# A change to a kernel

A Trainium2 kernel in Tile. Each change is traced through the code before it is run; then its result is given, and at the end why.

## The inputs

From the reference program:

~~~python
D_MODEL = 1024
BATCH = 1
SEQ = 2048
DEPTH = 2
CTX_LEN = 256
GRID_W = 64
Q_BLOCK = 128
ROPE_THETA = 10000.0
EPS = 1e-6
MLA_HEADS = 6
MLA_Q_RANK = 256
MLA_KV_RANK = 128
MLA_NOPE = 64
MLA_ROPE = 32
MLA_V = 64
MLA_WIDTH = MLA_HEADS * MLA_V
GQA_HEADS = 6
GQA_KV_HEADS = 2
GQA_HEAD_DIM = 64
GQA_WIDTH = GQA_HEADS * GQA_HEAD_DIM
CONV_CH = 256
CONV_K = 31
MIX_WIDTH = MLA_WIDTH + GQA_WIDTH + CONV_CH
L_MLA_KV = 0
L_MLA_KR = L_MLA_KV + MLA_KV_RANK
L_GQA_K = L_MLA_KR + MLA_ROPE
L_GQA_V = L_GQA_K + GQA_KV_HEADS * GQA_HEAD_DIM
KV_COLS = L_GQA_V + GQA_KV_HEADS * GQA_HEAD_DIM
OFF_MLA_Q = 0
OFF_KV = OFF_MLA_Q + MLA_Q_RANK
OFF_GQA_Q = OFF_KV + KV_COLS
OFF_CONV = OFF_GQA_Q + GQA_WIDTH
OFF_GATE = OFF_CONV + 2 * CONV_CH
IN_COLS = OFF_GATE + MIX_WIDTH
kernel_name = "hybrid_mla_gqa_conformer_dit"
_drawn_inputs = setup_inputs
def setup_inputs(seed: int = 0) -> dict:
    key = jax.random.key(seed)
    ks = jax.random.split(key, 24)
    f32 = jnp.float32
    nrm = lambda k, shape, s: jax.random.normal(k, shape, f32) * s
    L, D = DEPTH, D_MODEL
    return {
        'x': nrm(ks[0], (BATCH, SEQ, D), 1.0),
        'c': nrm(ks[1], (BATCH, D), 1.0),
        'ctx': nrm(ks[2], (BATCH, CTX_LEN, D), 1.0),
        'c_ctx': nrm(ks[3], (D,), 1.0),
        'norm_w': 1.0 + nrm(ks[4], (L, D), 0.05),
        'w_mod': nrm(ks[5], (L, D, 3 * D), 0.5 * D ** -0.5),
        'b_mod': nrm(ks[6], (L, 3 * D), 0.02),
        'w_in': nrm(ks[7], (L, D, IN_COLS), D ** -0.5),
        'mla_q_norm': 1.0 + nrm(ks[8], (L, MLA_Q_RANK), 0.05),
        'mla_w_uq': nrm(ks[9], (L, MLA_Q_RANK, MLA_HEADS * (MLA_NOPE + MLA_ROPE)), MLA_Q_RANK ** -0.5),
        'mla_kv_norm': 1.0 + nrm(ks[10], (L, MLA_KV_RANK), 0.05),
        'mla_w_ukv': nrm(ks[11], (L, MLA_KV_RANK, MLA_HEADS * (MLA_NOPE + MLA_V)), MLA_KV_RANK ** -0.5),
        'gqa_q_norm': 1.0 + nrm(ks[12], (L, GQA_HEAD_DIM), 0.05),
        'gqa_k_norm': 1.0 + nrm(ks[13], (L, GQA_HEAD_DIM), 0.05),
        'conv_dw_w': nrm(ks[14], (L, CONV_K, CONV_CH), CONV_K ** -0.5),
        'conv_dw_b': nrm(ks[15], (L, CONV_CH), 0.02),
        'conv_ln_w': 1.0 + nrm(ks[16], (L, CONV_CH), 0.05),
        'conv_ln_b': nrm(ks[17], (L, CONV_CH), 0.02),
        'conv_pw_w': nrm(ks[18], (L, CONV_CH, CONV_CH), CONV_CH ** -0.5),
        'conv_pw_b': nrm(ks[19], (L, CONV_CH), 0.02),
        'w_out': nrm(ks[20], (L, MIX_WIDTH, D), MIX_WIDTH ** -0.5),
        'final_norm_w': 1.0 + nrm(ks[21], (D,), 0.05),
    }
def setup_inputs(seed=0):
    import zlib
    import numpy as np
    out = dict(_drawn_inputs(seed))
    spreads = {}
    factors = {'ctx': 8.0,
     'c_ctx': 7.48,
     'norm_w': 8.0,
     'b_mod': 6.087,
     'mla_q_norm': 8.0,
     'mla_w_uq': 4.122,
     'mla_kv_norm': 8.0,
     'gqa_q_norm': 8.0,
     'gqa_k_norm': 8.0,
     'conv_dw_b': 8.0,
     'conv_ln_w': 8.0,
     'conv_ln_b': 8.0,
     'conv_pw_b': 8.0}
    for name, (base, spread) in spreads.items():
        noise = np.random.default_rng([zlib.crc32(name.encode()), seed]).standard_normal(out[name].shape)
        drawn = base * np.exp(spread * noise) if base else spread * noise
        out[name] = __import__('jax').numpy.asarray(drawn.astype(out[name].dtype))
    for name, factor in factors.items():
        out[name] = (out[name] * factor).astype(out[name].dtype)
    return out
~~~

## The kernel

This version passes the check below. Parts that the changes do not touch are left out, as marked.

~~~python
from collections import defaultdict
from contextlib import ExitStack
from types import SimpleNamespace
import concourse.bass as bass
import concourse.tile as tile
from concourse import mybir
from concourse._compat import with_exitstack
F32 = mybir.dt.float32
F32R = mybir.dt.float32r
AF = mybir.ActivationFunctionType
ALU = mybir.AluOpType
AX = mybir.AxisListType
PSUM = bass.MemoryType.PSUM
DRAM = bass.MemoryType.DRAM
SEQ, NCTX, D, DEPTH = 2048, 256, 1024, 2
NTOK = SEQ + NCTX
NT = NTOK // 128
NK = NTOK // 2
NQ = 5
CH = [(0, 512), (512, 512), (1024, 512), (1536, 512), (2048, 256)]
EPS = 1e-6
KD = D // 128
MH, GH = 6, 6
MQ = 96
KCONV = 31
HALO = KCONV // 2
NPAR = 3 * KD + DEPTH * (24 + KD + 2 + 3 + 2 * KCONV + 8)
NSIDE = 7
NSLOT = 16
NSLOTR = 7
CLIM = 3000
DEPTH0 = 8
HAS0 = 2
XV0, XV = range(KD), range(KD)
KEEP1 = True
AFTW = True
NMM = 2
LANES, LANES_P = 2, 3
TILES = ["a0", "g0", "a1", "g1", "ckv", "gk", "gv", "gate0", "kr", "ql0", "ql1", "gq0", "gate1", "gate2", "gq1",
         "gate3", "gq2", "gate4", "gate5", "gate6", "gate7"]
CTX_LAST = ("ckv", "kr", "gk", "gv")
FULL = [t for t in TILES if t != "kr"]
HEADS = list(range(MH, MH + GH)) + list(range(MH))
INF = float("inf")
MARGIN = 1000.0
def r32(ap):
    return ap.bitcast(F32R)
def key(ap):
    n = ap.tensor.name
    return (n, ap.offset % 8192 // 512) if n.startswith("big") else n
class Clock:
    COST = {"ACT": (100, 0.832), "DVE": (70, 1.042), "POOL": (150, 2.105)}
    SEM = 250
    LAG = {("ACT", "PE"): 300, ("DVE", "PE"): 280, ("POOL", "PE"): 230, ("PE", "ACT"): 197, ("DVE", "ACT"): 135,
           ("POOL", "ACT"): 100, ("ACT", "ACT"): 148, ("ACT", "DVE"): 150, ("PE", "DVE"): 196, ("DVE", "DVE"): 134,
           ("POOL", "DVE"): 130, ("ACT", "POOL"): 175, ("DVE", "POOL"): 155, ("POOL", "POOL"): 102}
    OWN_TABLE, TABLE_LOAD = (AF.Exp, AF.Silu, AF.Sigmoid, AF.Abs_reciprocal_sqrt), 1300
    def __init__(self):
        self.t = dict.fromkeys(("PE", "ACT", "DVE", "POOL", "SP", "HW", "DMA"), 0.0)
        self.w, self.r, self.by, self.reader = {}, {}, {}, {}
        self.pending = defaultdict(int)
        self.table = None
    @property
    def now(self):
        return self.t["PE"]
    def readable(self, ap):
        n = key(ap)
        return INF if self.pending[n] else self.w.get(n, 0.0) + (self.SEM if n in self.by else 0.0)
    def writable(self, ap):
        n = key(ap)
        return max(self.w.get(n, 0.0), self.r.get(n, 0.0)) + (self.SEM if n in self.by else 0.0)
    def note(self, eng, outs, ins, end):
        for a in outs:
# ... lines 74 to 77 left out
            else:
                self.by.pop(n, None)
        for a in ins:
            n = key(a)
# ... lines 82 to 84 left out
    def start(self, eng, outs, ins):
        t = self.t[eng]
        for a in ins:
            n = key(a)
            t = max(t, self.w.get(n, 0.0) + self.LAG.get((self.by.get(n), eng), 0))
        for a in outs:
            n = key(a)
            for end, e in ((self.w.get(n, 0.0), self.by.get(n)), (self.r.get(n, 0.0), self.reader.get(n))):
                if e != eng:
                    t = max(t, end + self.LAG.get((e, eng), 0))
        return t
    def issue(self, eng, op, kw):
        outs = [kw["out"]]
        ins = [v for k, v in kw.items() if k != "out" and isinstance(v, bass.AP)]
        assert not any(self.pending[key(a)] for a in ins), "read before its load"
        start = self.start(eng, outs, ins)
        if eng == "PE":
# ... lines 102 to 105 left out
        else:
            fixed, rate = self.COST[eng]
            big = [a for a in ins if a.free_size() > 8]
            if eng == "DVE" and not any(a.space == PSUM for a in big):
                start = max(start, self.t["POOL"])
            if kw.get("func") in self.OWN_TABLE and kw["func"] != self.table:
# ... lines 112 to 114 left out
            if op == "scalar_tensor_tensor":
                end += 50
            if eng == "DVE" and not any(a.space == PSUM for a in big):
                self.t["POOL"] = end
        self.t[eng] = end
        self.note(eng, outs, ins, end)
    def dma(self, out, in_):
        start = max(self.t["SP"], self.readable(in_), self.writable(out))
        self.t["SP"] = start
        self.t["HW"] = max(self.t["HW"], start) + 520
        self.t["DMA"] = max(self.t["DMA"], self.t["HW"]) + max(in_.nbytes(), out.nbytes()) / 360
        self.note(None, [out], [in_], self.t["DMA"] + 1900)
class Engine:
    def __init__(self, clock, name, eng):
        self.clock, self.name, self.eng = clock, name, eng
    def __getattr__(self, op):
        f = getattr(self.eng, op)
        def issue(**kw):
            self.clock.issue(self.name, op, kw)
            return f(**kw)
        return issue
class Slots:
    def __init__(self, clock, tiles):
        self.clock = clock
        self.free = list(tiles)
        self.by_name = {key(t): t for t in tiles}
    def extend(self, tiles):
        self.free += tiles
        self.by_name.update((key(t), t) for t in tiles)
    def when(self, n):
        if len(self.free) < n:
            return INF
        return sorted(self.clock.writable(t) for t in self.free)[n - 1]
    def has(self, n):
        return self.when(n) <= self.clock.now
    def take(self, n=1, leave=0):
        yield lambda: self.when(n + leave)
        self.free.sort(key=self.clock.writable)
        got, self.free = self.free[:n], self.free[n:]
        return got if n > 1 else got[0]
    def give(self, *aps):
        for a in aps:
            t = self.by_name[key(a)]
            assert not any(t is f for f in self.free)
            self.free.append(t)
class Sched:
    def __init__(self, clock, queue):
        self.clock, self.queue = clock, queue
        self.tasks, self.loads, self.stores = [], [], []
        self.slack = 0.0
    def add(self, prio, gen, lim=INF):
        self.tasks.append([prio, gen, None, lim])
        self.tasks.sort(key=lambda t: t[0])
    def load(self, out, in_):
        self.clock.pending[key(out)] += 1
        self.loads.append((out, in_, None))
    def store(self, out, in_, done=None):
        self.clock.pending[key(out)] += 1
        self.stores.append((out, in_, done))
    def when(self, cond):
        if cond is None:
            return 0.0
        if isinstance(cond, (list, tuple)):
            return max((self.when(c) for c in cond), default=0.0)
        if callable(cond):
            return cond()
        return self.clock.readable(cond) + (0.0 if key(cond) in self.clock.by else self.slack)
    def ready(self, task):
        w = self.when(task[2])
        if w == INF or task[3] == INF:
            return w
        return max(w, max(self.clock.t[e] for e in ("ACT", "DVE", "POOL")) - task[3])
    def flush(self):
        c = self.clock
        moved = False
        for q, ahead in ((self.loads, 8000), (self.stores, 4000)):
            i = 0
            while i < len(q):
                if max(c.t["HW"], c.t["DMA"]) > c.now + ahead:
                    break
                out, in_, done = q[i]
                if max(c.readable(in_), c.writable(out) if q is self.loads else 0.0) > c.now:
                    i += 1
                    continue
                q.pop(i)
                self.queue.dma_start(out=out, in_=in_)
                c.dma(out, in_)
                c.pending[key(out)] -= 1
                if done:
                    done()
                moved = True
        return moved
    def poll(self):
        moved = self.flush()
        for task in list(self.tasks):
            while self.ready(task) <= self.clock.now:
                moved = True
                try:
                    task[2] = next(task[1])
                except StopIteration:
                    self.tasks.remove(task)
                    break
                if task[2] is None:
                    break
        return moved
    def run(self, until=None):
        c = self.clock
        while not until() if until else self.tasks or self.loads or self.stores:
            if self.poll():
                continue
            times = [self.ready(t) for t in self.tasks]
            for q, ahead in ((self.loads, 8000), (self.stores, 4000)):
                times += [max(c.readable(i), c.writable(o) if q is self.loads else 0.0,
                              c.t["HW"] - ahead, c.t["DMA"] - ahead) for o, i, _ in q]
            c.t["PE"] = max(c.t["PE"] + 1, min(times))
            assert c.t["PE"] < INF, "stuck"
def runner(q, open_):
    while q or open_[0]:
        yield lambda: 0.0 if q or not open_[0] else INF
        if q:
            yield from q.pop(0)
@with_exitstack
def hybrid_dit(ctx: ExitStack, tc: tile.TileContext, I: dict, out: bass.AP):
    nc = tc.nc
    clk = Clock()
    V, A, G, T = (Engine(clk, n, e) for n, e in
                  (("DVE", nc.vector), ("ACT", nc.scalar), ("POOL", nc.gpsimd), ("PE", nc.tensor)))
    S = nc.sync
    ctx.enter_context(tc.manual_schedule())
    const = ctx.enter_context(tc.tile_pool(name="const", bufs=1))
    dram = ctx.enter_context(tc.tile_pool(name="dram", bufs=1, space=DRAM))
    ident = const.tile([128, 128], F32, name="ident")
    S.dma_start(out=ident, in_=I["ident"])
    ones_f = const.tile([128, 128], F32, name="ones_f")
    nc.vector.memset(ones_f, 1.0)
    ones_r = r32(ones_f)
    blk = const.tile([128, 128], F32, name="blk")
    nc.vector.memset(blk, 0.0)
    nc.vector.memset(blk[0:64, 0:64], 1.0)
    nc.vector.memset(blk[64:128, 64:128], 1.0)
    eps = const.tile([128, 1], F32, name="eps")
    nc.vector.memset(eps, EPS)
    big = [const.tile([128, 2, KD, 512], F32R, name=f"big{i}") for i in range(3)]
    flat = [big[1 + i].rearrange("p a k w -> p (a k w)") for i in range(2)]
    kH = [f[:, 0:NK] for f in flat]
    kL = [f[:, NK:2 * NK] for f in flat]
    vv = [f[:, 2 * NK:3 * NK].bitcast(F32).rearrange("p (j d) -> p j d", d=64) for f in flat]
    kR, kS = (flat[1][:, i * NK:(i + 1) * NK] for i in (3, 4))
    one_row = ones_f[0:1, :].unsqueeze(1).to_broadcast([1, NT // 2, 128])
    zm = const.tile([128, 128], F32, name="zm")
    nc.vector.memset(zm, 0.0)
    nc.vector.memset(zm[32:33, :], 1.0)
    nc.vector.memset(zm[96:97, :], 1.0)
    zm = r32(zm)
    qs = [[const.tile([128, 512], F32R, name=f"q{s}{i}") for s in "hl"] for i in range(NQ)]
    qd0 = const.tile([128, 512], F32R, name="qd0")
# ... lines 271 to 274 left out
    wraw = Slots(clk, [const.tile([128, KD, 128], F32, name=f"wraw{i}") for i in range(2)])
    wset = [[const.tile([128, KD, 128], F32R, name=f"w{s}{i}") for s in "hl"] for i in range(2)]
    def rnd(h, src):
        A.activation(out=h, in_=src, func=AF.Copy)
    def copy(o, src):
        A.activation(out=o, in_=src, func=AF.Copy)
    def rem(eng, lo, src, h):
        eng.tensor_tensor(out=lo, in0=src, in1=h.bitcast(F32), op=ALU.subtract)
    def mul(eng, o, a, b):
        eng.tensor_tensor(out=o, in0=a, in1=b, op=ALU.mult)
    def add(eng, o, a, b):
        eng.tensor_tensor(out=o, in0=a, in1=b, op=ALU.add)
    lent = [const.tile([128, 512], F32, name=f"lent{i}") for i in range(4)]
    tiny = Slots(clk, [const.tile([128, 2, 4], F32, name=f"tiny{i}") for i in range(3)])
    mods = [const.tile([128, 24, 2], F32, name=f"mod{l}") for l in range(DEPTH)]
    ascales = [const.tile([128, KD, 2], F32, name=f"ascale{l}") for l in range(DEPTH)]
    par = const.tile([128, NPAR], F32, name="par")
    S.dma_start(out=par, in_=I["par"])
    col = [0]
    def param(*dims):
        n = 1
        for d in dims:
            n *= d
        t = par[:, col[0]:col[0] + n]
        col[0] += n
        return t.rearrange("p (a b) -> p a b", b=dims[1]) if len(dims) > 1 else t
# ... lines 301 to 304 left out
    sc = const.tile([128, KD, 32], F32, name="sc")
    nc.vector.memset(sc, 0.0)
    nc.scalar.activation(out=sc[:, :, 0:2], in_=cc, func=AF.Silu)
    def chunks_of(l):
        return [0, 1, 2, 3] if l == DEPTH - 1 else [0, 1, 2, 3, 4]
    scratch = []
    for l in range(DEPTH):
        z = SimpleNamespace()
        scratch.append(z)
        def scr(name, shape):
            return dram.tile(shape, F32, name=f"{name}_{l}")
# ... lines 316 to 327 left out
        z.o = {(p, c): scr(f"o{p}_{c}", [2, 128, CH[c][1]]) for p in range(6) for c in cs}
        z.nm = {(h, c): scr(f"nm{h}_{c}", [CH[c][1]]) for h in range(MH + GH) for c in cs}
        z.sm = {c: scr(f"sm{c}", [12, CH[c][1]]) for c in cs}
        z.rc = {c: scr(f"rc{c}", [12, CH[c][1]]) for c in cs}
        z.x = {c: scr(f"x{c}", [KD, 128, CH[c][1]]) for c in cs}
        z.r = {c: scr(f"r{c}", [1, CH[c][1]]) for c in cs}
    def kv_parts(z, kv):
        if kv >= 2:
            h = kv - 2
            r = slice((h % 2) * 64, (h % 2) * 64 + 64)
            hi, lo, src = z.kn[h // 2][0, r, :], z.kn[h // 2][1, r, :], z.vm[:, :, h, :]
        else:
            r = slice(kv * 64, kv * 64 + 64)
            hi, lo, src = z.gk[0, r, :], z.gk[1, r, :], z.vg[:, :, kv, :]
        def tiles(ap):
            return ap.rearrange("p (j q) -> p j q", q=128)
        def of(ap, e):
            return ap.rearrange("p (j e q) -> p e j q", e=2, q=128)[:, e]
        parts = []
        for t, a in ((kH, hi), (kL, lo)):
            for e in range(2):
                parts.append((tiles(t[kv % 2][64 * e:64 * e + 64, :]), of(a, e)))
        if kv == 2:
            for e in range(2):
                for b in range(2):
                    parts.append((tiles(kR[64 * e + 32 * b:64 * e + 32 * b + 32, :]), of(z.kr[0], e)))
                parts.append((tiles(kS[64 * e:64 * e + 32, :]), of(z.kr[1], e)))
                parts.append((tiles(kS[64 * e + 32:64 * e + 33, :]), one_row))
        parts.append((vv[kv % 2], src.rearrange("j p d -> p j d")))
        return [(o.bitcast(F32), i) for o, i in parts]
    def q_parts(z, u, q):
        h, c = u
        W = CH[c][1]
        if h < MH:
            src = z.qm[h, c]
            n = src[:, 0:64, :]
        else:
            src = z.qg[(h - MH) // 2, c]
            n = src[:, (h - MH) % 2 * 64:(h - MH) % 2 * 64 + 64, :]
        parts = []
        for e in (0, 64):
            parts += [(q[i][e:e + 64, 0:W], n[i]) for i in range(2)]
            if h < MH:
                parts += [(q[2][e + 32 * i:e + 32 * i + 32, 0:W], src[i, 64:96, :]) for i in range(2)]
                parts.append((q[3][e:e + 32, 0:W], src[0, 64:96, :]))
        return [(o.bitcast(F32), i) for o, i in parts]
    def m_parts(u, q, row):
        W = CH[u[1]][1]
        return [(q[3][e:e + 1, 0:W].bitcast(F32), row.unsqueeze(0)) for e in (32, 96)]
    def projections(l):
        first, end = l == 0, l == DEPTH
        last = l == DEPTH - 1
        prev = None if first else scratch[l - 1]
        z = None if end else scratch[l]
        sch = Sched(clk, S)
        load, store = sch.load, sch.store
        done = set()
        at_item = [0]
        open_ = [True]
        def after(what):
            return lambda: 0.0 if what in done else INF
        def at(n):
            return lambda: 0.0 if at_item[0] >= n else INF
        def save(dst, src, slot):
            pool = next(p for p in (sb, sr, tiny) if p and key(slot) in p.by_name)
            store(dst, src.bitcast(F32), lambda: pool.give(slot))
        def late(ps, *ins):
            return lambda: max([clk.writable(ps)] + [clk.readable(a) for a in ins]) + MARGIN
        def mm3(ps, ops):
            yield late(ps, *[a for op in ops for a in op])
            n = 3 * len(ops)
            i = 0
            for wh, wl, xh, xl in ops:
                for a, b in ((wh, xh), (wh, xl), (wl, xh)):
                    T.matmul(out=ps, lhsT=a, rhs=b, start=(i == 0), stop=(i == n - 1))
                    i += 1
        def rstd(ps, n, W):
            r0 = (yield from sb.take())[:, 0:W]
            A.activation(out=r0, in_=ps, func=AF.Abs_reciprocal_sqrt, scale=1.0 / n, bias=eps)
            yield r0
            V.scalar_tensor_tensor(out=ps, in0=ps, scalar=EPS * n, in1=r0, op0=ALU.add, op1=ALU.mult)
            V.scalar_tensor_tensor(out=ps, in0=ps, scalar=-0.5 / n, in1=r0, op0=ALU.mult, op1=ALU.mult)
            V.scalar_tensor_tensor(out=ps, in0=ps, scalar=1.5, in1=r0, op0=ALU.add, op1=ALU.mult)
            sb.give(r0)
        def colsum(ps, mat, s):
            yield late(ps, s)
            T.matmul(out=ps, lhsT=mat, rhs=s, start=True, stop=True)
        ochunks = [] if first else chunks_of(l - 1)
        ogroups = [] if first else [[0], [1, 2], ochunks[3:]]
# ... lines 417 to 422 left out
        n_out = len(items)
        if not end:
            for cs in ([0, 1, 4], [2, 3]):
                ids = []
                for nm in TILES:
                    wsrc.append(("i", nm))
                    ids.append(len(wsrc) - 1)
                for q in [ids[0:2]] + [[i] for i in ids[2:-2]] + [ids[-2:]]:
                    for c in cs:
                        for i in q:
                            if not (last and c == 4 and wsrc[i][1] not in CTX_LAST):
                                items.append((i, c, "i", wsrc[i][1]))
        w_last, x_first, x_last = {}, {}, {}
# ... lines 436 to 439 left out
        def w_loads():
            yield after("w_mod" if first else "S2")
            for j, (kind, what) in enumerate(wsrc):
                raw = yield from wraw.take()
                if kind == "o":
                    load(raw, I["w_out"][l - 1, what])
                elif what == "kr":
                    load(raw[:, :, 0:32], I["w_kr"][l])
                else:
                    load(raw, I["w_in"][l, FULL.index(what)])
                whl[j] = raw
                done.add(("raw", j))
# ... lines 452 to 474 left out
        before = {}
        for k in order:
            p = [q for q in order if hold[q] == hold[k] and x_first[q] < x_first[k]]
            before[k] = x_last[p[-1]] if p else None
        def operand(who):
            t = big[hold[who]]
            if who[1] == 4:
                t = t[:, 0].rearrange("p (s k) (e w) -> p s (k e) w", s=2, e=2)
            return t[:, 0], t[:, 1]
        def freed(who):
            if before[who] is None:
                return after("S1") if who == ("o", 1) else None
            return after(("item", before[who]))
        def mains():
            for n, (j, c, kind, what) in enumerate(items):
                at_item[0] = n
                W = CH[c][1]
# ... lines 492 to 496 left out
                M = 64 if what == "kr" else 128
# ... lines 498 to 511 left out
            open_[0] = False
        def recip(h, c):
            n = CH[c][1] // 128
            t = (yield from tiny.take())
            load(t[:, 0, 0:n], prev.sm[c][h].rearrange("(p j) -> p j", p=128))
            yield t
            r = t[:, 0, 0:n]
            V.reciprocal(out=r, in_=r)
            yield t
            save(prev.rc[c][h].rearrange("(p j) -> p j", p=128), r, t)
            done.add(("rc", h, c))
        lanes, open_lanes = [], [True]
        def y_k(c, k):
            W = CH[c][1]
# ... lines 526 to 540 left out
            else:
                load(t, prev.cv[c][k - 6])
            if not aux:
                acc = g
                if k < 6:
# ... lines 546 to 555 left out
            else:
                yield t
                acc = (yield from aux.take())[:, 0:W]
                copy(acc, t)
                if not own:
                    sb.give(t)
                if k < 6:
# ... lines 563 to 566 left out
                    sb.give(r)
                    if not own:
                        sb.give(ob)
                yield [acc, g]
# ... lines 571 to 580 left out
        def out_post(n, c, o, ps):
# ... lines 582 to 604 left out
            if o == KD - 1:
                yield sums[c]
                bank = (yield from aux.take())[:, 0:W]
                yield from colsum(bank, ones_f, sums[c])
                sb.give(sums.pop(c))
                yield from rstd(bank, D, W)
                yield bank
                if end:
                    for q, xq in enumerate(kept.pop(c)):
                        V.scalar_tensor_tensor(out=xq, in0=xq, scalar=fw[:, q:q + 1], in1=bank,
                                               op0=ALU.mult, op1=ALU.mult)
# ... lines 616 to 624 left out
        def x_part(c, k):
            t0, W = CH[c]
            if not first:
                return prev.x[c][k]
            return I["x"][k][:, t0:t0 + W] if c < 4 else I["ctx"][k]
        def stats(c, keep, start):
            t0, W = CH[c]
            yield start
            s = None
            tiles = []
            for k in range(KD):
                while len(tiles) < (KD if keep else min(k + 2, KD)) and (keep or len(tiles) <= k or sb.has(4)):
                    xk = (yield from sb.take())[:, 0:W]
                    load(xk, x_part(c, len(tiles)))
# ... lines 639 to 641 left out
                A.activation(out=sq, in_=tiles[k], func=AF.Square)
                if s is None:
                    s = sq
                else:
# ... lines 646 to 659 left out
        def x_prep(c):
# ... lines 661 to 663 left out
            if first:
                yield [after(("r", c)), after(("mod", l))]
                r = xr.pop(c)
            else:
                yield [at(max(0, x_first["i", c] - 16)), after(("xr", c))]
# ... lines 669 to 678 left out
            def fetch():
                xk = (yield from sb.take())[:, 0:W]
                load(xk, x_part(c, len(tiles)))
                tiles.append(xk)
# ... lines 683 to 724 left out
            def fetch():
                w = yield from sb.take()
                k, j = todo[len(ws)]
                load(w, I["w_mod"][m, k, :, cols[j]:cols[j] + 512])
                ws.append(w)
                if len(ws) == len(todo):
                    done.add("w_mod")
# ... lines 732 to 803 left out
        def tok(c):
            t0, W = CH[c]
            return slice(t0, t0 + W)
        def post(nm, c, ps):
            if nm == "kr":
                yield from post_kr(c, ps)
# ... lines 810 to 847 left out
        def post_kr(c, ps):
            W = CH[c][1]
# ... lines 850 to 873 left out
        def squared(t, W):
            sq = (yield from sb.take())[:, 0:W]
            A.activation(out=sq, in_=t, func=AF.Square)
            return sq
        def post_gv(c, t):
# ... lines 879 to 884 left out
            for j in range(n):
                T.transpose(out=pt[:, j * 128:(j + 1) * 128], in_=t[:, j * 128:(j + 1) * 128], identity=ident)
            sb.give(t)
            yield pt
# ... lines 889 to 892 left out
        def post_ckv(c, t):
# ... lines 894 to 917 left out
            for j in range(W // 128):
                ps = (yield from aux.take())[:, 0:384]
                v = yield from sb.take()
                js = slice(j * 128, (j + 1) * 128)
                yield from mm3(ps, [(ch[:, js], cl[:, js], uv_h, uv_l)])
                sch.add(1, v_out(ps, v, t0 // 128 + j))
# ... lines 924 to 926 left out
        def v_out(ps, v, j):
            yield ps
            copy(v[:, 0:384], ps)
            aux.give(ps)
            save(z.vm[j].rearrange("p h d -> p (h d)"), v[:, 0:384], v)
        def split_out(ps, h, lo, P, W, dh, dl):
            yield ps
            rnd(h[0:P, 0:W], ps[0:P, :])
            yield h
            rem(V, lo[0:P, 0:W], ps[0:P, :], h[0:P, 0:W])
            aux.give(ps)
            save(dh, h[0:P, 0:W], h)
            save(dl, lo[0:P, 0:W], lo)
        def post_ql(c, ts):
# ... lines 941 to 957 left out
            for k in range(2):
# ... lines 959 to 965 left out
                hs.append((h, lo))
            mt = None
            if c < 4:
                mt = yield from sb.take()
# ... lines 970 to 982 left out
        def q_out(c, ps, h, lo, mt, hd, left):
            W = CH[c][1]
# ... lines 985 to 996 left out
            else:
                V.tensor_scalar(out=ps[0:96, :], in0=ps[0:96, :], scalar1=float(MQ) ** -0.5, scalar2=None,
                                op0=ALU.mult)
            yield from split_out(ps, h, lo, 96, W, z.qm[hd, c][0], z.qm[hd, c][1])
# ... lines 1001 to 1029 left out
        def conv_run():
            while conv_left[0]:
                yield lambda: 0.0 if convs or not conv_left[0] else INF
                if convs:
                    conv_left[0] -= 1
                    yield from conv(convs.pop(0))
        def conv(c):
            t0, W = CH[c]
# ... lines 1038 to 1110 left out
            for o in range(2):
                ps = (yield from aux.take())[:, 0:W]
                t = (yield from sb.take())[:, 0:W]
                os_ = slice(o * 128, (o + 1) * 128)
                yield from mm3(ps, [(pw_h[:, i, os_], pw_l[:, i, os_], zs[i][0], zs[i][1]) for i in range(2)])
                yield ps
# ... lines 1117 to 1120 left out
        def first_unit():
            u = HEADS[0], 0
            q4 = [*qs[0], None, qd0]
            a, b = qs[0]
            yield [after(("item", x_last["i", 4]))] + [after(("gk", c)) for c in range(len(CH))]
# ... lines 1126 to 1130 left out
            yield [a, b, kH[0], kL[0]]
            mt, nt = (yield from sb.take()), (yield from sr.take())
            mx, nm = mt[:, 0:24].rearrange("p (q e) -> p q e", e=6), nt[:, 0:4]
            todo = [(n, e, q) for n in range(3) for e in range(2) for q in range(4)]
            left = [len(todo)]
            def lane():
                while todo:
                    n, e, q = todo.pop(0)
                    o, w = n * 512, min(512, NK - n * 512)
                    ps = (yield from aux.take())[:, 0:w]
                    r = slice(64 * e, 64 * e + 64)
                    T.matmul(out=ps, lhsT=a[r, q * 128:q * 128 + 128], rhs=kH[0][r, o:o + w], start=True, stop=True)
                    yield ps
                    V.tensor_reduce(out=mx[:, q, 2 * n + e:2 * n + e + 1], in_=ps, op=ALU.max, axis=AX.X)
                    aux.give(ps)
                    left[0] -= 1
                    yield
            for _ in range(2):
                sch.add(5, lane(), 6000)
            yield lambda: INF if left[0] else 0.0
            V.tensor_reduce(out=nm, in_=mx, op=ALU.max, axis=AX.X, negate=True)
            sb.give(mt)
            row = z.nm[u]
            save(row.rearrange("(j p) -> p j", p=128), nm, nt)
            yield lambda: INF if clk.pending[key(row)] else 0.0
            for o, i in m_parts(u, q4, row):
                load(o, i)
            yield [after(("ql", c)) for c in chunks_of(l)] + [after(("qg", 0, 1))]
            for o, i in q_parts(z, (HEADS[0], 1), [*qs[1], None, None]):
                load(o, i)
        def all_y(todo):
            for c, k in todo:
                yield [after("S0"), lambda: 0.0 if not lanes else INF]
                lanes.append(y_k(c, k))
        def rest_y():
            yield from all_y([(c, k) for c in ochunks[2:] for k in range(KD)])
            open_lanes[0] = False
        sb = aux = mm = sr = wn = None
        if not first:
            sb = Slots(clk, lent)
            sch.add(1, w_loads())
# ... lines 1172 to 1176 left out
            sch.slack = 3000.0
            yield SimpleNamespace(sch=sch, done=done, recip=recip)
            sch.slack = 0.0
        with ExitStack() as es:
            wk = es.enter_context(tc.tile_pool(name=f"wk{l}", bufs=1, reuse_waits="tile"))
            pb = es.enter_context(tc.tile_pool(name=f"pb{l}", bufs=1, space=PSUM, reuse_waits="tile"))
            new = [wk.tile([128, 512], F32, name=f"sb{l}_{i}") for i in range(NSLOT + (10 if end else 0))]
# ... lines 1184 to 1186 left out
            sr = Slots(clk, [] if end else [big[1][:, 1, k, :] for k in range(1, KD)]
                       + [wk.tile([128, 512], F32R, name=f"sr{l}_{i}") for i in range(NSLOTR)])
            wn = Slots(clk, [wk.tile([128, 512 + 2 * HALO], F32, name=f"wn{l}_{i}") for i in range(0 if end else 2)])
            mm = Slots(clk, [pb.tile([128, 512], F32, name=f"mm{l}_{i}") for i in range(3 if end else NMM)])
            aux = Slots(clk, [pb.tile([128, 512], F32, name=f"aux{l}_{i}") for i in range(5 if end else 8 - NMM)])
            if not end:
                sw = es.enter_context(tc.tile_pool(name=f"sw{l}", bufs=1, reuse_waits="tile"))
                p = pars[l]
                qn, kvn, gkn, dww, dwb, lnw, lnb, pwb = p.qn, p.kvn, p.gkn, p.dww, p.dwb, p.lnw, p.lnb, p.pwb
                gqs = p.gqn
                V.tensor_scalar(out=gqs, in0=p.gqn, scalar1=0.125, scalar2=None, op0=ALU.mult)
                uv_h = sw.tile([128, 384], F32R, name=f"uv_h{l}")
                uv_l = sw.tile([128, 384], F32R, name=f"uv_l{l}")
# ... lines 1200 to 1203 left out
            else:
                sch.add(2, rest_y())
                for _ in range(LANES_P):
                    sch.add(2, runner(lanes, open_lanes))
            if not end:
                if first:
                    sch.add(2, stats(0, True, None))
                    sch.add(2, mod_part(0, 0, 0))
                    sch.add(3, stats(1, KEEP1, after(("raw", 1)) if AFTW else after("w_mod")))
# ... lines 1213 to 1227 left out
            sch.run()
    def dma(out, in_):
        S.dma_start(out=out, in_=in_)
        clk.dma(out, in_)
    def attention(l, out_proj):
        z = scratch[l]
        with ExitStack() as ps_:
            pp = ps_.enter_context(tc.tile_pool(name=f"pp{l}", bufs=1, reuse_waits="tile"))
            ac = ps_.enter_context(tc.tile_pool(name=f"ac{l}", bufs=2, reuse_waits="tile"))
            mp = ps_.enter_context(tc.tile_pool(name=f"mp{l}", bufs=3, reuse_waits="tile"))
            op = ps_.enter_context(tc.tile_pool(name=f"op{l}", bufs=2, reuse_waits="tile"))
            fp = ps_.enter_context(tc.tile_pool(name=f"fp{l}", bufs=3, reuse_waits="tile"))
            cd = ps_.enter_context(tc.tile_pool(name=f"cd{l}", bufs=1, reuse_waits="tile"))
            done = out_proj.done
            p_s = ps_.enter_context(tc.tile_pool(name=f"p_s{l}", bufs=2, space=PSUM, reuse_waits="tile"))
            p_o = ps_.enter_context(tc.tile_pool(name=f"p_o{l}", bufs=1, space=PSUM, reuse_waits="tile"))
            p_m = ps_.enter_context(tc.tile_pool(name=f"p_m{l}", bufs=3, space=PSUM, reuse_waits="tile"))
            own = [pp.tile([128, 1024], F32, name=f"p{l}_{i}") for i in range(6)]
            more = [t.rearrange("p k c -> p (k c)") for t in wraw.by_name.values()]
            ring = [*own[0:3], more[0], *own[3:6], more[1]]
            def buffer(u):
                if u[0] == MH - 1 and len(ring) > 6:
                    ring[:] = [t for t in ring if any(t is a for a in own)]
                    done.add("S2")
                ring.append(ring.pop(0))
                return ring[-1]
            f = flat[1][:, 5 * NK:5 * NK + 2048]
            qc = [f[:, 512 * i:512 * i + 512] for i in range(4)] + [cd.tile([128, 512], F32R, name=f"qc{l}")]
            qd = [qd0] + [cd.tile([128, 512], F32R, name=f"qd{l}_{i}") for i in range(1, NQ)]
            for t in qd[1:]:
                nc.gpsimd.memset(t.bitcast(F32), 0.0)
            qall = [[*qs[i], qc[i], qd[i]] for i in range(NQ)]
            def kv_id(h):
                return 2 + h if h < MH else (h - MH) // 3
            def load_kv(kv):
                for o, i in kv_parts(z, kv):
                    dma(out=o, in_=i)
            units = [(h, c) for h in HEADS for c in chunks_of(l)]
            qt = {}
            def load_q(u):
                qt[u] = qall[units.index(u) % NQ]
                assert sum(t is qt[u] for t in qt.values()) == 1
                for o, i in q_parts(z, u, qt[u]):
                    dma(out=o, in_=i)
            rows_due = []
            def rows_step():
                for r in rows_due:
                    r[0] -= 1
                    h, c = u = r[1]
                    row = z.nm[h, c]
                    if r[0] == ROW_IN:
                        dma(row.rearrange("(j p) -> p j", p=128), r[2].bitcast(F32))
                    elif r[0] == 0:
                        for o, i in m_parts(u, qt[u], row):
                            dma(out=o, in_=i)
                while rows_due and rows_due[0][0] <= 0:
                    rows_due.pop(0)
            loaded = [1]
            def max_stream():
                for i, u in enumerate(units[1:], 1):
                    h, c = u
                    n = CH[c][1] // 128
                    ahead = i + 2 if c == 3 else i + 1
                    while loaded[0] < min(ahead, len(units) - 1):
                        loaded[0] += 1
                        load_q(units[loaded[0]])
                    a, _, cr, _ = qt[u]
                    k = kH[kv_id(h) % 2]
                    mx = mp.tile([128, 4, 6], F32, tag="mx", name="mx")
                    nm = mp.tile([128, 4], F32R, tag="nm", name="nm")
                    ops = [(a, k)] + ([(cr, kR)] if h < MH else [])
                    def banks():
                        return [p_m.tile([128, 512], F32, tag="m", name="m") for _ in range(2)]
                    def scores(ps, q, o, w, at=0):
                        for i, (x, y) in enumerate(ops):
                            for e in range(2):
                                r = slice(64 * e, 64 * e + 64)
                                T.matmul(out=ps[e][:, at:at + w], lhsT=x[r, q * 128:q * 128 + 128], rhs=y[r, o:o + w],
                                         start=(i == 0), stop=(i == len(ops) - 1))
                    if c < 4:
                        for q in range(n):
                            for i in range(2):
                                ps = banks()
                                scores(ps, q, i * 512, 512)
                                for e in range(2):
                                    V.tensor_reduce(out=mx[:, q, 2 * i + e:2 * i + e + 1], in_=ps[e], op=ALU.max,
                                                    axis=AX.X)
                                yield
                    ps = banks()
                    for q in range(n):
                        scores(ps, q, NK - 128, 128, q * 128)
                    for e in range(2):
                        V.tensor_reduce(out=mx[:, 0:n, 4 + e], in_=ps[e][:, 0:n * 128].rearrange("p (q k) -> p q k", k=128),
                                        op=ALU.max, axis=AX.X)
                    V.tensor_reduce(out=nm[:, 0:n], in_=mx[:, 0:n, 0 if c < 4 else 4:6], op=ALU.max, axis=AX.X,
                                    negate=True)
                    rows_due.append([ROW_IN + 1, u, nm[:, 0:n]])
                    yield
            st = {}
            def s_pair(u, j, t):
                h, c = u
                W = CH[c][1]
                a, b, cr, d = qt[u]
                hi, lo = kH[kv_id(h) % 2], kL[kv_id(h) % 2]
                ps = p_s.tile([128, 1024], F32, tag="s", name="s")
                ps = ps.rearrange("p (e w) -> p e w", e=2)[:, :, 0:W]
                ks = slice(t // 2 * 128, t // 2 * 128 + 128)
                ops = [(hi[:, ks], a, 64), (hi[:, ks], b, 64), (lo[:, ks], a, 64)]
                if h < MH:
                    ops += [(kR[:, ks], cr, 64), (kS[:, ks], d, 33)]
                else:
                    ops += [(zm, d, 33)]
                for i, (x, y, n) in enumerate(ops):
                    for e in range(2):
                        r = slice(64 * e, 64 * e + n)
                        T.matmul(out=ps[:, e, :], lhsT=x[r, :], rhs=y[r, 0:W], start=(i == 0), stop=(i == len(ops) - 1))
                p = buffer(u)[:, 0:2 * W]
                A.activation(out=p.rearrange("p (e w) -> p e w", e=2), in_=ps, func=AF.Exp)
                return p
            def sums(u, j, p, N):
                s = st.setdefault(u, {})
                side = u[0] >= MH and N > 2
                if j == 0:
                    s["acc"] = p
                elif j == 1:
                    acc = ac.tile([128, 1024], F32, tag="acc", name="acc")
                    add(G, acc, s["acc"], p)
                    s["acc"] = acc
                elif side and j == N - 2:
                    s["p"] = p
                elif side and j == N - 1:
                    s["last"] = s.pop("p"), p, buffer(u)
                else:
                    add(G, s["acc"], s["acc"], p)
            folds = []
            def fold_step():
                while folds:
                    u = folds.pop(0)
                    W = CH[u[1]][1]
                    f = fp.tile([128, 512], F32, tag="f", name="f")[:, 0:W]
                    a = st[u]["acc"]
                    add(V, f, a[:, 0:W], a[:, W:2 * W])
                    st[u]["fold"] = f
            def pv_pair(u, j, t, N, p):
                h, c = u
                W = CH[c][1]
                v = vv[kv_id(h) % 2]
                s = st[u]
                if j == 0:
                    s["o"] = p_o.tile([128, 512], F32, tag="o", name="o")[:, 0:W]
                for e in range(2):
                    T.matmul(out=s["o"][e * 64:e * 64 + 64, :], lhsT=v[:, t + e, :], rhs=p[:, e * W:(e + 1) * W],
                             start=(j == 0), stop=(j == N - 1))
                if j == N - 1:
                    if "last" in s:
                        p0, p1, d = s.pop("last")
                        add(V, d, p0, p1)
                        add(G, s["acc"], s["acc"], d)
                    ended.append(u)
                    e1 = op.tile([128, 512], F32, tag="e1", name="e1")[:, 0:W]
                    A.activation(out=e1, in_=s["o"], func=AF.Copy)
                    r = slice((h % 2) * 64, (h % 2) * 64 + 64)
                    o = z.o[h // 2, c]
                    dma(out=o[0, r, :], in_=e1[0:64, :])
                    dma(out=o[1, r, :], in_=e1[64:128, :])
                    fin.append(u)
            fin, ended = [], []
            def finish(last=False):
                if any(u == (MH - 2, chunks_of(l)[-1]) for u in fin):
                    done.add("S1")
                while fin:
                    W = CH[fin[0][1]][1]
                    us = [u for u in fin if CH[u[1]][1] == W and "fold" in st[u]][0:2 if W == 512 else 1]
                    if not us or (W == 512 and len(us) < 2 and not last):
                        break
                    zs = p_s.tile([128, 1024], F32, tag="s", name="s")[:, 0:W]
                    for e, u in enumerate(us):
                        T.matmul(out=zs[e * 64:e * 64 + 64, :], lhsT=ones_f[:, 0:64], rhs=st[u]["fold"],
                                 start=True, stop=True)
                    P = 64 * len(us)
                    e2 = op.tile([128, 512], F32, tag="e1", name="e2")[:, 0:W]
                    A.activation(out=e2[0:P, :], in_=zs[0:P, :], func=AF.Copy)
                    for e, u in enumerate(us):
                        h, c = u
                        fin.remove(u)
                        st.pop(u)
                        dma(out=z.sm[c][h:h + 1, :], in_=e2[64 * e:64 * e + 1, :])
                        out_proj.sch.add(1, out_proj.recip(h, c))
            LAG = 1
            ROW_IN = 3
            LEAD = 16
            qt[units[0]], qt[units[1]] = qall[0:2]
            o, i = kv_parts(z, 0)[-1]
            dma(out=o, in_=i)
            stream = max_stream()
            behind = LEAD - 9
            steps = []
            for u in units:
                N = 1 if u[1] == 4 else NT // 2
                for j in range(N):
                    steps.append((u, j, (16 if u[1] == 4 else 2 * j), N))
            pend = []
            def batch(pend):
                u, j, _, N, _ = pend[0]
                if N == 1:
                    return 1
                if u[0] == MH - 1:
                    return 3
                return 5 if j == 0 else 4
            for u, j, t, N in steps:
                if u[0] == 0:
                    done.add("S0")
                rows_step()
                p = s_pair(u, j, t)
                if j == N - 1:
                    qt.pop(u)
                if u[0] == MH - 1:
                    out_proj.sch.poll()
                next(stream, None)
                if behind:
                    behind -= 1
                    next(stream)
                sums(u, j, p, N)
                pend.append((u, j, t, N, p))
                if len(pend) >= LAG + batch(pend):
                    finish()
                    if pend[0][3] > 1:
                        folds += ended
                        ended.clear()
                    for x in [pend.pop(0) for _ in range(batch(pend))]:
                        pv_pair(*x)
                    fold_step()
                out_proj.sch.poll()
                h, c = u
                if c == 0 and j == LAG + 1 and (h < MH or (h - MH) % 3 == 0):
                    if kv_id(h) < MH + 1:
                        load_kv(kv_id(h) + 1)
            while pend:
                finish()
                for x in [pend.pop(0) for _ in range(batch(pend))]:
                    pv_pair(*x)
            folds += ended
            fold_step()
            finish(True)
    stage = [projections(l) for l in range(DEPTH + 1)]
    for _ in stage[0]:
        pass
    for l in range(DEPTH):
        attention(l, next(stage[l + 1]))
        for _ in stage[l + 1]:
            pass
_OUT = (1, SEQ, D)
def _rope(n_half, pos):
    import numpy as np
    f = np.float32(10000.0) ** (-np.arange(n_half, dtype=np.float32) / np.float32(n_half))
    ang = pos.astype(np.float32)[None, :] * f.astype(np.float32)[:, None]
    return np.cos(ang).astype(np.float32), np.sin(ang).astype(np.float32)
def _arrays(inputs):
    import numpy as np
    g = {k: np.asarray(v) for k, v in inputs.items()}
    L = DEPTH
    def cols(v):
        return np.ascontiguousarray(v.reshape(L, -1, 128).transpose(0, 2, 1))
    a = {}
    a["x"] = g["x"].reshape(SEQ, D).T.reshape(KD, 128, SEQ)
    a["ctx"] = g["ctx"].reshape(NCTX, D).T.reshape(KD, 128, NCTX)
    a["w_mod"] = g["w_mod"].reshape(L, KD, 128, 3 * D)
    w = g["w_in"].reshape(L, KD, 128, -1)
    def perm(w0):
        return np.concatenate([w0 + h * 64 + ax * 32 + s * 16 + np.arange(16)
                               for h in range(2) for s in range(2) for ax in range(2)])
# ... lines 1499 to 1508 left out
    p2 = perm(0)
    gqn, gkn = (np.concatenate([g[n], g[n]], axis=1)[:, p2][:, :, None] for n in ("gqa_q_norm", "gqa_k_norm"))
    dww = g["conv_dw_w"].reshape(L, KCONV, 2, 128).transpose(0, 3, 2, 1).reshape(L, 128, 2 * KCONV)
    layers = [cols(g["b_mod"]), cols(g["norm_w"]), cols(g["mla_q_norm"]), cols(g["mla_kv_norm"]), gqn, gkn, dww]
# ... lines 1513 to 1520 left out
    a["w_out"] = g["w_out"].reshape(L, KD, 128, KD, 128).transpose(0, 3, 2, 1, 4)
    a["ident"] = np.eye(128, dtype=np.float32)
    row = np.repeat(np.arange(SEQ // 64), 64)
    col = np.tile(np.arange(64), SEQ // 64)
    scale = np.float32(MQ ** -0.5)
    cr, sr = _rope(8, row)
    cc, sc = _rope(8, col)
    c32 = np.concatenate([cr, cr, cc, cc])
    s32 = np.concatenate([-sr, sr, -sc, sc])
    a["ktab"] = np.concatenate([c32, s32])
    a["mtab"] = np.concatenate([np.full((64, SEQ), scale, np.float32), c32 * scale, s32 * scale])
    cr, sr = _rope(16, row)
    cc, sc = _rope(16, col)
    a["gc"] = np.concatenate([cr, cc] * 4)
    a["gs"] = np.concatenate([sr, sc, -sr, -sc] * 2)
    return {k: np.ascontiguousarray(v, dtype=np.float32) for k, v in a.items()}
def kernel(**inputs):
    import numpy as np
    import concourse.bacc as _bacc
    from concourse.bass_utils import run_bass_kernel_spmd as _run
    nc = _bacc.Bacc("TRN2", target_bir_lowering=False, num_devices=1)
    arrays = _arrays(inputs)
    aps = {k: nc.dram_tensor(f"in_{k}", v.shape, F32, kind="ExternalInput").ap() for k, v in arrays.items()}
    o = nc.dram_tensor("out_0", (KD, 128, SEQ), F32, kind="ExternalOutput").ap()
    with tile.TileContext(nc) as tc:
        hybrid_dit(tc, aps, o)
    r = _run(nc, [{f"in_{k}": v for k, v in arrays.items()}], core_ids=[0])
    return np.ascontiguousarray(r.results[0]["out_0"].reshape(D, SEQ).T).reshape(_OUT)
~~~

## The check

Each version is built for the chip and then run in the instruction-level simulator with its race detector on. The run must end, and the outputs must be finite and agree with the reference within bounds. A version can fail by a data race, a semaphore race, a deadlock, NaN or inf, wrong values, a read of memory that it has not written, or a refusal by the build. The simulator fills memory that was never written with NaN and refuses most reads of bytes that still belong to an earlier tile. Tile gives a tile its slot at its first write; tiles of one tag take their slots in the order in which the code first writes them, while other ready work may be reordered; a deadlock over slots is found when the kernel is built.

## Change 1, to the kernel above

~~~diff
--- before.py
+++ after.py
@@ -1270,13 +1270,27 @@
                 for o, i in q_parts(z, u, qt[u]):
                     dma(out=o, in_=i)
             rows_due = []
+            turn = mp.tile([128, 64], F32R, name="turn", bufs=1)
+            for e in (0, 64):
+                V.tensor_copy(out=turn[e:e + 64, :], in_=ident[e:e + 64, e:e + 64])
+            def turned(nm):
+                n = nm.shape[1]
+                nt = mp.tile([4, 128], F32R, tag="nt", name="nt", bufs=1)[0:n, :]
+                for e in range(2):
+                    r = slice(64 * e, 64 * e + 64)
+                    ps = p_m.tile([128, 512], F32, tag="m", name="m")[0:n, 0:64]
+                    T.matmul(out=ps, lhsT=nm[r, :], rhs=turn[r, :], start=True, stop=True)
+                    V.tensor_copy(out=nt[:, r], in_=ps)
+                return nt
             def rows_step():
                 for r in rows_due:
                     r[0] -= 1
                     h, c = u = r[1]
                     row = z.nm[h, c]
-                    if r[0] == ROW_IN:
-                        dma(row.rearrange("(j p) -> p j", p=128), r[2].bitcast(F32))
+                    if r[0] == ROW_IN + 1:
+                        r[2] = turned(r[2])
+                    elif r[0] == ROW_IN:
+                        dma(row.rearrange("(j p) -> j p", p=128), r[2].bitcast(F32))
                     elif r[0] == 0:
                         for o, i in m_parts(u, qt[u], row):
                             dma(out=o, in_=i)
@@ -1321,7 +1335,7 @@
                                         op=ALU.max, axis=AX.X)
                     V.tensor_reduce(out=nm[:, 0:n], in_=mx[:, 0:n, 0 if c < 4 else 4:6], op=ALU.max, axis=AX.X,
                                     negate=True)
-                    rows_due.append([ROW_IN + 1, u, nm[:, 0:n]])
+                    rows_due.append([ROW_IN + (3 if i > 1 else 2), u, nm[:, 0:n]])
                     yield
             st = {}
             def s_pair(u, j, t):
@@ -1388,10 +1402,16 @@
                     A.activation(out=e1, in_=s["o"], func=AF.Copy)
                     r = slice((h % 2) * 64, (h % 2) * 64 + 64)
                     o = z.o[h // 2, c]
-                    dma(out=o[0, r, :], in_=e1[0:64, :])
-                    dma(out=o[1, r, :], in_=e1[64:128, :])
+                    later.append((o[0, r, :], e1[0:64, :], None))
+                    later.append((o[1, r, :], e1[64:128, :], None))
                     fin.append(u)
-            fin, ended = [], []
+            fin, ended, later = [], [], []
+            def stores():
+                while later:
+                    o, i, u = later.pop(0)
+                    dma(out=o, in_=i)
+                    if u:
+                        out_proj.sch.add(1, out_proj.recip(*u))
             def finish(last=False):
                 if any(u == (MH - 2, chunks_of(l)[-1]) for u in fin):
                     done.add("S1")
@@ -1411,11 +1431,13 @@
                         h, c = u
                         fin.remove(u)
                         st.pop(u)
-                        dma(out=z.sm[c][h:h + 1, :], in_=e2[64 * e:64 * e + 1, :])
-                        out_proj.sch.add(1, out_proj.recip(h, c))
+                        later.append((z.sm[c][h:h + 1, :], e2[64 * e:64 * e + 1, :], u))
+                    if not last:
+                        break
+                    stores()
             LAG = 1
             ROW_IN = 3
-            LEAD = 16
+            LEAD = 17
             qt[units[0]], qt[units[1]] = qall[0:2]
             o, i = kv_parts(z, 0)[-1]
             dma(out=o, in_=i)
@@ -1450,6 +1472,7 @@
                 sums(u, j, p, N)
                 pend.append((u, j, t, N, p))
                 if len(pend) >= LAG + batch(pend):
+                    stores()
                     finish()
                     if pend[0][3] > 1:
                         folds += ended
@@ -1466,9 +1489,11 @@
                 finish()
                 for x in [pend.pop(0) for _ in range(batch(pend))]:
                     pv_pair(*x)
+                stores()
             folds += ended
             fold_step()
             finish(True)
+            stores()
     stage = [projections(l) for l in range(DEPTH + 1)]
     for _ in stage[0]:
         pass
~~~

### Trace

1. Hunks in order.
 - `turn`: [128,64] F32R in `mp`, `bufs=1`, two 64×64 identities copied from `ident`. `turned` adds `nt` (`bufs=1`), two "m" PSUM tiles, two matmuls and two DVE copies. `rows_step` calls it at count `ROW_IN + 1`, and the row DMA becomes `(j p) -> j p`.
 - The row counter starts at 5, or 6 for a `c == 4` unit, instead of 4.
 - The `e1` DMAs go into the list `later`, and `stores()` issues them.
 - `finish` queues the `sm` DMA, adds `recip` from `stores()`, and makes one group per call unless `last`.
 - `LEAD` goes from 16 to 17. `stores()` is called before `finish` in the loop, after each tail batch and at the end.

2. Values of the turned row. `lhsT=nm[r, :]` is [64,n] and `rhs=turn[r, :]` is [64,64], so `ps[j,m]` is the sum over k of nm[k,j]·I[k,m], which is nm[64e+m, j]. It lands in `nt[j, 64e+m]`. The DMA writes row[128j+p] = nt[j,p] = nm[p,j], which the old `p j` pattern also wrote. For `c == 4`, n is 2 and `nt` is cut to `[0:n, :]`. Both operands are F32R tiles written by DVE; a product with 1 and zeros adds no new rounding. Values agree.

3. Who writes `turn`? `ident[e:e+64, e:e+64]` supplies the diagonal blocks, for e=64 into partitions 64 to 127, matching `nm[r, :]`. Both copies precede any `rows_step`. Each output is 64 fp32 columns starting at partition 0, inside one bank.

4. Could the two row tiles collide in a PSUM bank? The Trainium skill's PSUM page warns that different row tiles writing one bank at once collide. Here each `e` takes its own `p_m.tile(...)`, so consecutive matmuls sit in different banks, and a slot of tag "m" returns only after its DVE reader. The stream holds two "m" tiles inside one `next` and none across a `yield`. Banks total 2·2 + 1 + 3 = 8, as before.

5. Space. Attention pools: `pp` 24576, `ac` 8192, `op` 4096, `fp` 6144, `cd` 5·2048 = 10240, together 53248. `mp` holds mx 3·96 = 288 and nm 3·32 = 96 when padded, so 53632. New: turn 256 and nt 512, giving 54400. The limit is near, since the printed constants come to about 158272. A projection stage stacks on the same constants 16·2048 + 7·2048 + 2·2176 + 2·1536 = 54528 when padded, plus unseen lines. That stage already fits, and 54400 is below it.

6. Row timing. `behind = 8`, so after step s≥7 the stream has had s+9 calls. Unit 1 ends on call 9, at step 4 (calls 9 and 10). Its counter 5 becomes 4 at step 5 (`turned`), 3 at step 6 (DMA), 0 at step 9. `rows_step` precedes `s_pair` there, and unit 1's first step is 9: just in time.
 Unit 2: call 18, step 9, counter 5; `turned` at 10, DMA at 11, `m_parts` at 14, use at 18. A middle 9-step unit always gets nine steps between append and use. A `c == 4` unit gets seventeen. The last units follow the same counts.

7. Does `nt` with one buffer stall? The c3 row is appended at step s, turned at s+1 and sent at s+2. The c4 row is appended at s+1 and turned at s+3. By that `rows_step` c3's DMA has already been issued, at s+2, so before c4's `nt` is written. All other rows are farther apart. The `nm` tag has three slots and at most two wait.

8. Does the longer lead break the five query slots? When stream unit i starts, with c=3, the current unit is i−2 at j=1, and `ahead` loads up to i+2: five units, equal to `NQ`. With c=0 after a c4, the current unit is i−3 at j=2 and the load is i+1: five again. With c=1 it is i−3 at j=2 and i+1: five. At step 10, i=3 loads units 4 and 5 while 1 to 3 live, unit 0 having popped at step 8. The assertion in `load_q` holds.

9. Do the deferred stores exhaust `op` (tag "e1", two slots)? A third write before the first tile's DMA is emitted could be a slot deadlock. Each trigger first empties `later`, then `finish` writes at most one e2 because of `if not last: break`, then the batch writes at most one e1. Batches are 5+4, 3+3+3 or 1, so none holds two unit ends. Maximum two.
 Without that break, the trigger at a new head's c0 end would have made an e2 for (c2,c3), an e2 for c4 and an e1; the break moves c4's to the next trigger.

10. Tail, where `finish` runs before `stores`. Layer 0: the last loop trigger, on arrival of c4, ends c3 and leaves one e1 pending. Tail `finish` finds only c2 folded, so breaks with no e2; c4's pv writes the second e1; then `stores()`. Two tiles. `finish(True)` calls `stores()` after each group.
 Layer 1: the last trigger is j=6 of the last unit; only c2 is folded, no e2. The tail writes one e1, then stores. It fits as well.

11. Fold tiles, three slots. At a head change c2, c3 and c4 are folded: three. The next trigger consumes c2 and c3 and the one after it c4, before or with the c0 fold at that trigger's end (`finish` precedes `fold_step`). Never four.

12. Does any reader overtake a deferred DMA? `sm` is sent and only then `out_proj.recip(*u)` is added, in the same `stores()` trip. The o DMA of a unit is queued a trigger before its sums are made, so it is emitted before `("rc", h, c)` can appear. The line of `y_k` that gates the o load is left out. "S1" still sees the unit in `fin`, after its pv was issued. The final `stores()` runs inside the `with`, before the pools close.

13. Weighing. No fault was found. The riskiest new access is the delayed read of `e1`/`e2` with two slots, closed by `if not last: break` together with `stores()` ahead of `finish()`; next is unit 1's row arriving exactly at step 9, closed by its counter of 5. What remains open is the unseen gate in `y_k` and the narrow F32R matmul, on which the Trainium skill states no limit that it breaks. The forecast is a pass.

Verdict before the run: it passes the check (chance of passing: 83 in 100).

### Result

The version passed the check. It also gave the right result on a Trainium2 chip.

## Why change 1 passed

A near version deadlocked:

~~~text
DeadlockException: Deadlock detected!
Tile e1_11411 (needed by I-11412, InstActivation from kernel.py::134) is waiting for a slot of tag 'e1' (without tag= or offset=, a tile's tag is its name) of pool 'op0' (bufs=2); all of that tag's slots are held by e2_11397, e2_11401.
Tile m_11487 (needed by I-11489, InstMatmult from kernel.py::134) is waiting for a slot of tag 'm' (without tag= or offset=, a tile's tag is its name) of pool 'p_m0' (bufs=3); all of that tag's slots are held by m_11468, m_11471, m_11486.
If the tiles on a line above must be live at the same time, raise bufs= for their tag or give some of them another tag.
  line 1565, in kernel: with tile.TileContext(nc) as tc:
~~~

From that version to this one:

~~~diff
--- before.py
+++ after.py
@@ -246,5 +246,4 @@
     ident = const.tile([128, 128], F32, name="ident")
     S.dma_start(out=ident, in_=I["ident"])
-    ident_r = r32(ident)
     ones_f = const.tile([128, 128], F32, name="ones_f")
     nc.vector.memset(ones_f, 1.0)
@@ -1272,4 +1271,7 @@
                     dma(out=o, in_=i)
             rows_due = []
+            turn = mp.tile([128, 64], F32R, name="turn", bufs=1)
+            for e in (0, 64):
+                V.tensor_copy(out=turn[e:e + 64, :], in_=ident[e:e + 64, e:e + 64])
             def turned(nm):
                 n = nm.shape[1]
@@ -1278,5 +1280,5 @@
                     r = slice(64 * e, 64 * e + 64)
                     ps = p_m.tile([128, 512], F32, tag="m", name="m")[0:n, 0:64]
-                    T.matmul(out=ps, lhsT=nm[r, :], rhs=ident_r[r, r], start=True, stop=True)
+                    T.matmul(out=ps, lhsT=nm[r, :], rhs=turn[r, :], start=True, stop=True)
                     V.tensor_copy(out=nt[:, r], in_=ps)
                 return nt
@@ -1334,5 +1336,5 @@
                     V.tensor_reduce(out=nm[:, 0:n], in_=mx[:, 0:n, 0 if c < 4 else 4:6], op=ALU.max, axis=AX.X,
                                     negate=True)
-                    rows_due.append([ROW_IN + 3, u, nm[:, 0:n]])
+                    rows_due.append([ROW_IN + (3 if i > 1 else 2), u, nm[:, 0:n]])
                     yield
             st = {}
@@ -1431,4 +1433,7 @@
                         st.pop(u)
                         later.append((z.sm[c][h:h + 1, :], e2[64 * e:64 * e + 1, :], u))
+                    if not last:
+                        break
+                    stores()
             LAG = 1
             ROW_IN = 3
~~~

The tightest place is tag "e1": `op` has `bufs=2`, and both `e1` in `pv_pair` and `e2` in `finish` draw on it. Their DMAs now sit in `later`, so a slot comes back only after `stores()` has emitted the reader.

Each trigger of the main loop runs `stores()`, `finish()`, then the `pv_pair` batch. In layer 0 the trigger at `j` = 5 of a new head's c0 (batches of 5 and 4) folds the previous head's c3 and c4, with c2 already folded. The next trigger, at the end of c0, could make one `e2` for (c2, c3), one for c4, and then c0's `e1`: three tiles, with no DMA emitted between.

`if not last:` / `break` limits that trigger to one `e2`, so an `e1` is the second tile. With `last` set, `stores()` runs after every group. The tail loop also stays at two.

The near version lacks these three lines and stops there: the `e1` waits while both slots are "held by e2_11397, e2_11401". That the two are the (c2, c3) group and c4 is likely, by this count. The wait on tag 'm' is likely downstream; the message does not give its cause. The rule that a slot stays held until its queued reader comes is read from the code and the message.

The trace in hindsight. The forecast was right. Step 9 decided it: it counted two `e2` and one `e1` without the break, the same tiles that the near version's message names. Step 10's tail count holds on recount: c3's and c4's `e1` in layer 0, one `e1` in layer 1.

Unit 1's row, appended at step 4 with counter 5, reaches 0 at step 9; the printed constants still come to 158272 bytes a partition.

Step 12 rested partly on the left-out gate in `y_k`. The simulator pass settles that doubt for this version under its race detector. The chip run, a separate result, showed the right values with the narrow F32R matmul that step 13 left open.

To carry over. When DMAs that read pool tiles are moved into a list that is emitted later, count the tiles of each tag written between two drains of the list, including triggers where one call makes several groups, and compare with `bufs`.
